# A change to a kernel

A Trainium2 kernel in raw Bass. Each change is traced through the code before it is run; then its result is given, and at the end why.

## The inputs

From the reference program:

~~~python
D_MODEL = 1024
BATCH = 1
SEQ = 2048
DEPTH = 1
GRID_W = 64
D_MIX = 1024
EPS = 1e-6
HG_HEADS = 4
HG_DK = 128
HG_DV = 128
HG_KW = HG_HEADS * HG_DK
HG_VW = HG_HEADS * HG_DV
CHUNK = 64
ATT_HEADS = 8
ATT_KV_HEADS = 2
ATT_DH = 64
ATT_GROUP = ATT_HEADS // ATT_KV_HEADS
ATT_QW = ATT_HEADS * ATT_DH
ATT_KVW = ATT_KV_HEADS * ATT_DH
ROPE_THETA = 10000.0
Q_BLOCK = 128
D_IN = 2 * HG_KW + HG_KW + 2 * HG_VW + ATT_QW + 2 * ATT_KVW
D_FF = -(-8 * D_MODEL // (3 * 256)) * 256
kernel_name = "hybrid_hgrn2_axial_gqa_encoder"
_drawn_inputs = setup_inputs
def setup_inputs(seed: int = 0) -> dict:
    key = jax.random.key(seed)
    ks = jax.random.split(key, 16)
    f32 = jnp.float32
    gain = lambda k, shape: 1.0 + 0.02 * jax.random.normal(k, shape, f32)
    return {
        "x": jax.random.normal(ks[0], (BATCH, SEQ, D_MODEL), f32),
        "norm1_w": gain(ks[1], (DEPTH, D_MODEL)),
        "w_in": jax.random.normal(ks[2], (DEPTH, D_MODEL, D_IN), f32) * D_MODEL ** -0.5,
        "lb_logits": 0.5 * jax.random.normal(ks[3], (2, DEPTH + 1, HG_KW), f32),
        "hg_norm_w": gain(ks[4], (DEPTH, HG_DV)),
        "q_norm_w": gain(ks[5], (DEPTH, ATT_DH)),
        "k_norm_w": gain(ks[6], (DEPTH, ATT_DH)),
        "att_norm_w": gain(ks[7], (DEPTH, ATT_QW)),
        "w_out": jax.random.normal(ks[8], (DEPTH, D_MIX, D_MODEL), f32) * D_MIX ** -0.5,
        "norm2_w": gain(ks[9], (DEPTH, D_MODEL)),
        "w_gate_up": jax.random.normal(ks[10], (DEPTH, D_MODEL, 2 * D_FF), f32) * D_MODEL ** -0.5,
        "w_down": jax.random.normal(ks[11], (DEPTH, D_FF, D_MODEL), f32) * D_FF ** -0.5,
        "final_norm_w": gain(ks[12], (D_MODEL,)),
    }
def setup_inputs(seed=0):
    import zlib
    import numpy as np
    out = dict(_drawn_inputs(seed))
    spreads = {}
    factors = {'lb_logits': 3.491,
     'hg_norm_w': 7.853,
     'q_norm_w': 4.456,
     'k_norm_w': 4.398,
     'att_norm_w': 4.717,
     'norm2_w': 4.733,
     'final_norm_w': 2.893}
    for name, (base, spread) in spreads.items():
        noise = np.random.default_rng([zlib.crc32(name.encode()), seed]).standard_normal(out[name].shape)
        drawn = base * np.exp(spread * noise) if base else spread * noise
        out[name] = jnp.asarray(drawn.astype(out[name].dtype))
    for name, factor in factors.items():
        out[name] = (out[name] * factor).astype(out[name].dtype)
    return out
~~~

## The kernel

This version passes the check below. Parts that the changes do not touch are left out, as marked.

~~~python
import concourse.bass as bass
from concourse import mybir
from contextlib import ExitStack
FP32 = mybir.dt.float32
F32R = mybir.dt.float32r
ACT = mybir.ActivationFunctionType
ALU = mybir.AluOpType
AX = mybir.AxisListType
P = 128
L = 2048
D = 1024
KD = D // P
NT = L // P
BANK = 512
EPS = 1e-6
HG = 4
HGW = HG * P
CHUNK = 64
CPT = P // CHUNK
AH, KVH, DH = 8, 2, 64
GROUP = AH // KVH
AQW, AKW = AH * DH, KVH * DH
NS = AH + KVH
WB = 256
FEATURE_COLS = 3 * HGW
TOKEN_COLS = 2 * HGW + AQW + 2 * AKW
C_I, C_G, C_AQ, C_AK = 0, HGW, 2 * HGW, 2 * HGW + AQW
DFF = 2816
NF = DFF // P
HALF = L // 2
HT = HALF // P
SPLIT = 3
def f32(ap):
    return ap.bitcast(FP32)
def stage_semaphore(nc, sems, name):
    sems.append(nc.alloc_semaphore(name=name))
    return sems[-1]
def stage_block(nc, ctx, sems):
    def clear():
        nc.clear_and_free_semaphores(sems)
# ... lines 41 to 163 stand in the diff
    FU = 2 * TB
    ctx, sems = ExitStack(), []
    with ctx:
        def sb(name, shape, dt=FP32):
            return ctx.enter_context(nc.sbuf_tensor(name, shape, dt))
        def sem(name):
            return stage_semaphore(nc, sems, name)
# ... lines 171 to 191 stand in the diff
        def _(sp):
            def load(b, s):
                sp.dma_start(raw[s][:, :, :], w_cols[:, :, bass.ds(b * WB, WB)]).then_inc(w_arrived[s], 16)
            def load_after_split(b, s):
                sp.wait_ge(w_split, b - 1)
                load(b, s)
            def store_feature(b, with_k):
                for g in range(4):
                    f, half, s = g // 2, g % 2, g % 2
                    tile = 2 * b + f
                    cols = slice(half * 2 * BANK, (half + 1) * 2 * BANK)
                    sp.wait_ge(u_out, b * FU + 2 * g + 2)
                    if not with_k:
                        sp.dma_start(q_scr[tile, :, cols], stage[s][0][:, :]).then_inc(stored[s], 16)
                    else:
                        sp.dma_start(f_scr[bass.ds(tile - HG, 1), :, cols].rearrange("o p t -> (o p) t"),
                                     stage[s][0][:, :]).then_inc(stored[s], 16)
                        sp.dma_start(k_scr[bass.ds(tile - HG, 1), :, cols].rearrange("o p t -> (o p) t"),
                                     stage[s][1][:, :]).then_inc(k_stored[s], 16)
            def store_token(b):
                for g in range(4):
# ... lines 213 to 227 stand in the diff
                    store_feature(2 * i + s, True)
            for b in range(FB, NB):
                if b + 2 < NB:
                    load_after_split(b + 2, b % 2)
                store_token(b)
            for s in range(2):
                sp.wait_ge(stored[s], 16 * 2 * NB)
                sp.wait_ge(k_stored[s], 16 * 2 * (FB - 2))
        @block.gpsimd
        def _(pool):
            def split(b, s, used):
                pool.wait_ge(w_arrived[s], 16 + 8 * (b - s))
                if used is not None:
                    pool.wait_ge(u_done, used)
                pool.sem_inc(w_slot_free, 1)
# ... lines 243 to 248 stand in the diff
                split(2 * i, 0, (2 * i - 1) * FU)
                split(2 * i + 1, 1, 2 * i * FU)
            for b in range(FB + 2, NB):
# ... lines 252 to 263 stand in the diff
                            (lambda k: w_hi[s][:, k, f * P:(f + 1) * P], lambda k: w_lo[s][:, k, f * P:(f + 1) * P]),
                            (lambda k: hT_hi[:, k, cols], lambda k: hT_lo[:, k, cols]), KD).then_inc(u_done, 1)
            def token_block(b, s):
                pe.wait_ge(w_split, b + 1)
                for t in range(NT):
                    pe.wait_ge(u_out, b * NT - FB * (NT - FU) + t - 7)
                    toks = slice(t * P, (t + 1) * P)
                    split_products(
# ... lines 272 to 293 stand in the diff
                    ins.then_inc(act_done, 1)
            def token_units(b, func):
                for t in range(NT):
                    n = unit0(b) + t
# ... lines 298 to 316 stand in the diff
            nc.vector.tensor_max(top, l0, l1).then_inc(lb_step, 1)
            dve.wait_ge(lb_step, 1)
            nc.vector.tensor_sub(l0, l0, top)
            nc.vector.tensor_sub(l1, l1, top).then_inc(lb_step, 1)
            dve.wait_ge(lb_exped, 1)
            nc.vector.tensor_add(total, lb_exp[:, :, 0, :], lb_exp[:, :, 1, :]).then_inc(lb_step, 1)
            dve.wait_ge(lb_step, 3)
            nc.vector.reciprocal(inverse, total).then_inc(lb_step, 1)
            dve.wait_ge(lb_step, 4)
            nc.vector.tensor_mul(lb[:, :].rearrange("p (d h) -> p d h", h=HG), lb_exp[:, :, 0, :],
                                 inverse).then_inc(lb_step, 1)
# ... lines 328 to 339 stand in the diff
                    else:
                        col = bass.ds(tile - HG, 1)
                        nc.vector.tensor_scalar(stage[s][0][:, cols], sig[n % 2][0][:, :], one_less[:, col], lb[:, col],
                                                ALU.mult, ALU.add)
                        if n % 2 == 0:
                            dve.wait_ge(k_stored[s], 32 * (b - 2) + 16 * (g // 2) + 16)
                        nc.vector.tensor_scalar(stage[s][1][:, cols], sig[n % 2][1][:, :], one_less[:, col], None,
                                                ALU.mult).then_inc(u_out, 1)
            def token_units(b, kind, heads):
                for t in range(NT):
                    g = t // 4
                    s, cols = g % 2, slice((t % 4) * WB, (t % 4 + 1) * WB)
                    if kind == "copy":
                        dve.wait_ge(u_done, unit0(b) + t + 1)
                    else:
                        dve.wait_ge(act_done, unit0(b) + t + 1 - 2 * NT)
                    if t % 4 == 0:
                        dve.wait_ge(stored[s], 32 * b + 16 * (g // 2))
                    out = stage[s][0][:, cols]
                    if kind == "copy":
                        nc.vector.tensor_copy(out, ps[t % 8][:, 0:WB]).then_inc(u_out, 1)
                    elif kind == "silu":
                        nc.vector.tensor_mul(out, ps[t % 8][:, 0:WB], sig[t % 2][0][:, 0:WB]).then_inc(u_out, 1)
                    else:
                        n = (heads.stop - heads.start)
                        nc.vector.tensor_copy(out, ps[t % 8][:, 0:WB])
                        nc.vector.tensor_reduce(head_squares[:, t, heads],
                                                sig[t % 2][0][:, 0:n * DH].rearrange("p (h c) -> p h c", c=DH),
# ... lines 368 to 378 stand in the diff
                token_units(FB + b, kind, heads)
def wait_for(eng, sem, value):
    if not isinstance(value, int) or value > 0:
        eng.wait_ge(sem, value)
def pass_waits(eng, steps):
    eng.sem_inc(steps, 1)
def flat(t):
    return t[:, :, :].rearrange("p h t -> p (h t)")
def recurrence(nc, const, forward, o_back, o_squares, q_scr, f_scr, k_scr, tok_scr, mix_scr):
    way = "forward" if forward else "back"
    ctx, sems = ExitStack(), []
    with ctx:
        def sb(name, shape, dt=FP32):
            return [ctx.enter_context(nc.sbuf_tensor(f"{way}_{name}{s}", shape, dt)) for s in range(2)]
        def pb(name, n):
            return [ctx.enter_context(nc.psum_tensor(f"{way}_{name}{s}", [P, BANK], FP32)) for s in range(n)]
        def sem(name):
            return stage_semaphore(nc, sems, f"{way}_{name}")
# ... lines 397 to 403 left out
        o_tile, squares = sb("o_tile", [P, HGW]), sb("o_sq", [P, HGW])
        state = [ctx.enter_context(nc.sbuf_tensor(f"{way}_state{m}", [P, HG, P], FP32)) for m in range(2 * CPT)]
        keep = ctx.enter_context(nc.sbuf_tensor(f"{way}_keep", [P, HG, CHUNK], mybir.dt.int32))
        restart = ctx.enter_context(nc.sbuf_tensor(f"{way}_restart", [P, HG * P], FP32))
# ... lines 408 to 411 left out
        turned, turned_copied = sem("k_turned_psum"), sem("k_turned_ready")
# ... lines 413 to 416 left out
        squared, prepared, zeroed = sem("o_squared"), sem("constants_ready"), sem("constants_zeroed")
# ... lines 418 to 421 left out
        block = stage_block(nc, ctx, sems)
        def first_token(n):
            return n * P if forward else L - P - n * P
# ... lines 425 to 447 left out
        def _(sp):
            def load(tile, here, scr, n, s, used, value):
                wait_for(sp, used, value)
                pass_waits(sp, sp_steps)
                sp.dma_start(tile[s][:, :, :], scr.rearrange("h p t -> p h t")[:, :, bass.ds(first_token(n), P)]).then_inc(here[s], 16)
# ... lines 453 to 484 left out
        def _(pool):
# ... lines 486 to 492 left out
            for c in range(CPT):
                pool.wait_ge(prepared, 1 + c)
                half, sign = keep[c * CHUNK:(c + 1) * CHUNK, :, :], 1 if forward else -1
                nc.gpsimd.affine_select(out=half, in_=half, compare_op=ALU.is_ge, fill=0, base=0,
                                        pattern=[[0, HG], [sign, CHUNK]], channel_multiplier=-sign).then_inc(prepared, 1)
            def gates(n, s):
# ... lines 499 to 657 left out
                    last = nc.tensor.transpose(ps_turn[0][:, h * P:(h + 1) * P], k_out[s][:, h, :], const["ident"][:, :])
# ... lines 659 to 679 left out
def prepare_keys(nc, const, head_squares, head_rstd, rope_sb, k_turned, v_split, k_norm_w, rope, tok_scr):
    ctx, sems = ExitStack(), []
    with ctx:
        def sb(name, shape, dt=FP32):
            return ctx.enter_context(nc.sbuf_tensor(name, shape, dt))
        def sem(name):
            return stage_semaphore(nc, sems, name)
# ... lines 687 to 691 left out
        w_row, root = sb("k_norm_row", [P, DH]), sb("head_root", [P, NT, NS])
        ps = [ctx.enter_context(nc.psum_tensor(f"k_ps{b}", [P, BANK], FP32)) for b in range(8)]
        loaded, v_in, rooted, steps = sem("k_loaded"), sem("v_in"), sem("head_root_ready"), sem("k_steps")
        v_hi_ready, turned, copied = sem("v_hi_ready"), sem("k_turned_done"), sem("k_copied")
        block = stage_block(nc, ctx, sems)
        rows = tok_scr.rearrange("(t p) c -> p t c", p=P)
        @block.sync
        def _(sp):
            sp.dma_start(w_row[:, :], k_norm_w.partition_broadcast(P)).then_inc(loaded, 16)
            for j in range(2):
                sp.dma_start(rope_sb[:, j, :, :], rope[j].rearrange("(t p) c -> p t c", p=P)).then_inc(loaded, 16)
            sp.dma_start(keys[:, :, :, :].rearrange("p t h c -> p t (h c)"), rows[:, :, C_AK:C_AK + AKW]).then_inc(loaded, 16)
            sp.dma_start(values[:, :, :, :].rearrange("p t h c -> p t (h c)"),
                         rows[:, :, C_AK + AKW:TOKEN_COLS]).then_inc(v_in, 16)
        @block.scalar
        def _(act):
            nc.scalar.activation(root[:, :, :], head_squares[:, :, :], ACT.Sqrt, bias=const["eps"][:, :],
                                 scale=1.0 / DH).then_inc(rooted, 1)
            for b in range(8):
                act.wait_ge(turned, b + 1)
                t0 = 4 * (b % 4)
                nc.scalar.activation(k_turned[:, b // 4, t0 * P:(t0 + 4) * P], ps[b][:, :], ACT.Copy).then_inc(copied, 1)
        @block.gpsimd
        def _(pool):
            pool.wait_ge(v_in, 16)
            nc.gpsimd.tensor_copy(v_split[:, :, :, 0:DH], values[:, :, :, :]).then_inc(v_hi_ready, 1)
            pool.wait_ge(v_hi_ready, 1)
            nc.gpsimd.tensor_sub(v_split[:, :, :, DH:2 * DH], values[:, :, :, :], f32(v_split[:, :, :, 0:DH]))
# ... lines 720 to 741 left out
        def _(pe):
            pe.wait_ge(steps, 11)
            for b in range(8):
                for t in range(4):
                    last = nc.tensor.transpose(ps[b][:, t * P:(t + 1) * P],
                                               k_split[:, 4 * (b % 4) + t, b // 4, :, :].rearrange("p a c -> p (a c)"),
                                               const["ident"][:, :])
                last.then_inc(turned, 1)
def attention(nc, const, head_rstd, rope_sb, k_turned, v_split, att_squares, q_norm_w, tok_scr, mix_scr):
    ctx, sems = ExitStack(), []
    with ctx:
        def sb(name, shape, dt=FP32):
            return ctx.enter_context(nc.sbuf_tensor(name, shape, dt))
        def pb(name, banks=1):
            return ctx.enter_context(nc.psum_tensor(name, [P, banks * BANK], FP32))
        def sem(name):
            return stage_semaphore(nc, sems, name)
        NG = AH // GROUP
        SCALE = float(DH) ** -0.5
        w_row = sb("q_norm_row", [P, DH])
# ... lines 762 to 774 left out
        o_sum, o_att, squares = sb("o_sum", [P, GROUP, DH]), sb("o_att", [P, AQW]), sb("att_sq", [P, AQW])
# ... lines 776 to 780 left out
        turned, hi_ready, lo_ready = sem("probs_turned"), sem("probs_hi_ready"), sem("probs_lo_ready")
# ... lines 782 to 784 left out
        o_steps, o_ready, squared, stored = sem("o_sum_ready"), sem("o_att_ready"), sem("att_squared"), sem("att_stored")
        block = stage_block(nc, ctx, sems)
        def fill(t, j, first=False):
# ... lines 788 to 878 left out
            def turn(U, u, j):
                pe.wait_ge(exp_done, 2 * U + j // 2 + 1)
                wait_for(pe, lo_ready, 4 * U + j - 1)
                for c in range(4):
                    ins = nc.tensor.transpose(ps_t[j % 2][:, c * P:(c + 1) * P],
                                              probs[u % 4][:, (4 * j + c) * P:(4 * j + c + 1) * P], const["ident"][:, :])
                ins.then_inc(turned, 1)
# ... lines 886 to 982 left out
            def round_hi(t, u, j):
                U = t * AH + u
                if j == 0 and u % 2 == 0:
                    wait_for(act, multiplied, 4 * t + u // 2 - 1)
                act.wait_ge(turned, 4 * U + j + 1)
                nc.scalar.activation(probs_hi[u // 2 % 2][:, 4 * j:4 * j + 4, u % 2, :],
                                     ps_t[j % 2][:, :].rearrange("p (c q) -> p c q", q=P), ACT.Copy).then_inc(hi_ready, 1)
# ... lines 990 to 1039 left out
            def remainder(U, u, j):
                dve.wait_ge(hi_ready, 4 * U + j + 1)
                hi, lo = (x[u // 2 % 2][:, 4 * j:4 * j + 4, u % 2, :] for x in (probs_hi, probs_lo))
                nc.vector.tensor_sub(lo, ps_t[j % 2][:, :].rearrange("p (c q) -> p c q", q=P), f32(hi)).then_inc(lo_ready, 1)
# ... lines 1044 to 1075 left out
def project_output(nc, const, o_squares, att_squares, x2_squares, hg_norm_w, att_norm_w, w_out, x, tok_scr, mix_scr,
                   x2_scr):
    ctx, sems = ExitStack(), []
    with ctx:
        def sb(name, shape, dt=FP32):
            return ctx.enter_context(nc.sbuf_tensor(name, shape, dt))
        def pair(name, shape, dt=FP32):
            return [sb(f"{name}{s}", shape, dt) for s in range(2)]
        def sem(name):
            return stage_semaphore(nc, sems, name)
        raw = [sb(f"w_out_raw{k}", [P, D]) for k in range(2)]
        w_hi, w_lo = sb("w_out_hi", [P, KD, D], F32R), sb("w_out_lo", [P, KD, D], F32R)
# ... lines 1088 to 1093 left out
        x2, squares = pair("x2", [P, D]), sb("x2_sq", [P, D])
        ps_t = [ctx.enter_context(nc.psum_tensor(f"mix_ps_t{j}", [P, BANK], FP32)) for j in range(2)]
        ps_o = [[ctx.enter_context(nc.psum_tensor(f"x2_ps{s}{j}", [P, BANK], FP32)) for j in range(2)] for s in range(2)]
# ... lines 1097 to 1101 left out
        turned, hi_ready, lo_ready = sem("mix_turned"), sem("mixT_hi_ready"), sem("mixT_lo_ready")
        done, added, squared = sem("x2_product_done"), sem("x2_ready"), sem("x2_squared")
        stored = [sem(f"x2_stored{s}") for s in range(2)]
        ident = const["ident"]
        block = stage_block(nc, ctx, sems)
# ... lines 1107 to 1118 left out
            def load(t, s):
                rows = bass.ds(t * P, P)
                wait_for(sp, gained, 2 * t - 2)
                sp.dma_start(gate[s][:, :], tok_scr[rows, C_G:C_G + HGW]).then_inc(gate_here[s], 16)
                wait_for(sp, normed_ready, 2 * t - 2)
                sp.dma_start(mix[s][:, :], mix_scr[rows, :]).then_inc(mix_here[s], 16)
# ... lines 1125 to 1149 left out
        def _(pool):
            def step(t, s):
                pool.wait_ge(gate_here[s], 8 * (t - s) + 16)
                wait_for(pool, normed_ready, 2 * t - 2)
                nc.gpsimd.tensor_mul(heads(gain[s][:, :]), heads(gate[s][:, :]),
                                     hg_row[:, :].unsqueeze(1).to_broadcast([P, HG, P])).then_inc(gained, 1)
                pool.wait_ge(mix_here[s], 8 * (t - s) + 16)
                rstd = o_rstd[:, bass.ds(t, 1), :].rearrange("p o h -> p (o h)")
                nc.gpsimd.tensor_mul(heads(scaled[s][:, :]), heads(mix[s][:, 0:HGW]),
                                     rstd.unsqueeze(2).to_broadcast([P, HG, P])).then_inc(gained, 1)
            pool.wait_ge(rows_here, 32)
            pool.wait_ge(rstds, 2)
            steps(pool, step)
# ... lines 1163 to 1168 left out
            def round_hi(t, s):
                wait_for(act, done, t - 1)
                for j in range(2):
                    act.wait_ge(turned, 2 * t + j + 1)
                    nc.scalar.activation(m_hi[s][:, 4 * j:4 * j + 4, :], ps_t[j][:, :].rearrange("p (k t) -> p k t", t=P),
                                         ACT.Copy).then_inc(hi_ready, 1)
# ... lines 1175 to 1206 left out
            def remainder(t, s):
                for j in range(2):
                    dve.wait_ge(hi_ready, 2 * t + j + 1)
                    nc.vector.tensor_sub(m_lo[s][:, 4 * j:4 * j + 4, :], ps_t[j][:, :].rearrange("p (k t) -> p k t", t=P),
                                         f32(m_hi[s][:, 4 * j:4 * j + 4, :])).then_inc(lo_ready, 1)
# ... lines 1212 to 1239 left out
            def turn(t, s):
                pe.wait_ge(normed_ready, 2 * t + 2)
                for j in range(2):
                    wait_for(pe, lo_ready, 2 * t + j - 1)
                    for k in range(4 * j, 4 * j + 4):
                        last = nc.tensor.transpose(ps_t[j][:, (k % 4) * P:(k % 4 + 1) * P],
                                                   normed[s][:, k * P:(k + 1) * P], ident[:, :])
                    last.then_inc(turned, 1)
# ... lines 1248 to 1268 left out
def feed_forward(nc, const, half, x2_squares, w2_row, final_row, w_gate_up, w_down, x2_scr, out):
    NP = NF // 2
    TB = HALF // BANK
    YB = HT * D // BANK
    ctx, sems = ExitStack(), []
    with ctx:
        def sb(name, shape, dt=FP32):
            return ctx.enter_context(nc.sbuf_tensor(f"{name}_{half}", shape, dt))
        def pair(name, shape, dt=FP32):
            return [sb(f"{name}{s}", shape, dt) for s in range(2)]
        def pb(name, n):
            return [ctx.enter_context(nc.psum_tensor(f"{name}{j}_{half}", [P, BANK], FP32)) for j in range(n)]
        def sem(name):
            return stage_semaphore(nc, sems, f"{name}_{half}")
        y = sb("y", [P, HT, D])
        hT_hi, hT_lo = sb("h2T_hi", [P, KD, HALF], F32R), sb("h2T_lo", [P, KD, HALF], F32R)
# ... lines 1285 to 1289 left out
        root, rstd = sb("x2_root", [P, HT]), sb("x2_rstd", [P, HT])
# ... lines 1291 to 1293 left out
        h2_ready, turned, hi_ready, lo_ready = sem("h2_ready"), sem("h2_turned"), sem("h2T_hi_ready"), sem("h2T_lo_ready")
# ... lines 1295 to 1300 left out
        stored = sem("out_stored")
# ... lines 1302 to 1305 left out
        block = stage_block(nc, ctx, sems)
# ... lines 1307 to 1343 left out
        def _(act):
# ... lines 1345 to 1357 left out
            def round_act(f, s, i):
                wait_for(act, down_done, YB * i)
                for tb in range(TB):
                    cols = slice(tb * BANK, (tb + 1) * BANK)
                    act.wait_ge(activated, TB * f + tb + 1)
                    nc.scalar.activation(act_hi[s][:, cols], act_f[:, cols], ACT.Copy).then_inc(act_rounded, 1)
            nc.scalar.activation(root[:, :], x2_squares[:, tile0:tile0 + HT], ACT.Sqrt, bias=const["eps"][:, :],
                                 scale=1.0 / D).then_inc(rooted, 1)
# ... lines 1366 to 1392 left out
            nc.scalar.activation(y_root[:, :], y_total[:, :], ACT.Sqrt, bias=const["eps"][:, :],
                                 scale=1.0 / D).then_inc(y_rooted, 1)
        @block.vector
        def _(dve):
# ... lines 1397 to 1400 left out
            for t in range(HT + 1):
# ... lines 1402 to 1406 left out
                if t >= 1:
                    for j in range(2):
                        cols = (slice(None), slice(4 * j, 4 * j + 4), slice((t - 1) * P, t * P))
# ... lines 1410 to 1419 left out
            def remainder(f, s):
                for tb in range(TB):
                    cols = slice(tb * BANK, (tb + 1) * BANK)
                    dve.wait_ge(act_rounded, TB * f + tb + 1)
                    nc.vector.tensor_sub(act_lo[s][:, cols], act_f[:, cols], f32(act_hi[s][:, cols])).then_inc(act_ready, 1)
            def add(i):
                for n in range(YB):
                    t, cols = n // 2, slice((n % 2) * BANK, (n % 2 + 1) * BANK)
# ... lines 1428 to 1445 left out
            for t in range(HT):
                nc.vector.scalar_tensor_tensor(out=y[:, t, :], in0=y[:, t, :], scalar=y_rstd[:, t:t + 1],
                                               in1=final_row[:, :], op0=ALU.mult, op1=ALU.mult).then_inc(out_ready, 1)
        @block.tensor
        def _(pe):
            for t in range(HT):
                pe.wait_ge(h2_ready, t + 1)
                for j in range(2):
                    if t >= 2:
                        pe.wait_ge(lo_ready, 2 * t + j - 3)
                    for k in range(4 * j, 4 * j + 4):
                        last = nc.tensor.transpose(ps_y[2 * (t % 2) + j][:, (k % 4) * P:(k % 4 + 1) * P],
                                                   h2[t % 2][:, k * P:(k + 1) * P], const["ident"][:, :])
                    last.then_inc(turned, 1)
            def gate_up(f, s):
                pe.wait_ge(gu_ready, f + 1)
                for tb in range(TB):
                    cols = slice(tb * BANK, (tb + 1) * BANK)
                    for a, ps in ((0, ps_g), (1, ps_u)):
                        wait_for(pe, activated, TB * (f - 1) + tb + 1)
                        split_products(nc, ps[tb][:, :], (lambda k: gu_hi[s][:, k, a, :], lambda k: gu_lo[s][:, k, a, :]),
                                       (lambda k: hT_hi[:, k, cols], lambda k: hT_lo[:, k, cols]), KD).then_inc(gated, 1)
            def down(i):
                pe.wait_ge(d_ready, i + 1)
                pe.wait_ge(act_ready, 2 * TB * (i + 1))
                for n in range(YB):
                    t, cols = n // 2, slice((n % 2) * BANK, (n % 2 + 1) * BANK)
                    toks = slice(t * P, (t + 1) * P)
                    wait_for(pe, y_added, YB * i + n - 3)
                    split_products(nc, ps_y[n % 4][:, :], (lambda a: act_hi[a][:, toks], lambda a: act_lo[a][:, toks]),
                                   (lambda a: d_hi[:, a, cols], lambda a: d_lo[:, a, cols]), 2).then_inc(down_done, 1)
            pe.wait_ge(lo_ready, 2 * HT)
# ... lines 1478 to 1484 left out
            with pe.Fori(2, NP) as i:
                pair_of_tiles(i)
            down(NP - 1)
def load_rows(nc, rows):
    ctx, sems = ExitStack(), []
    with ctx:
        rows_here = stage_semaphore(nc, sems, "final_rows_here")
        block = stage_block(nc, ctx, sems)
        @block.sync
        def _(sp):
            for tile, weights in rows:
                sp.dma_start(tile[:, :], weights.partition_broadcast(P)).then_inc(rows_here, 16)
            sp.wait_ge(rows_here, 16 * len(rows))
def encoder_layer(nc, out, x, norm1_w, w_in, lb_logits, hg_norm_w, q_norm_w, k_norm_w, att_norm_w, w_out, norm2_w,
                  w_gate_up, w_down, final_norm_w, rope):
    ctx = ExitStack()
    with ctx:
        def sb(name, shape, dt=FP32):
            return ctx.enter_context(nc.sbuf_tensor(name, shape, dt))
        def scratch(name, shape):
            return nc.dram_tensor(name, shape, FP32, kind="Internal").ap()
        q_scr, f_scr, k_scr = scratch("q_scr", (HG, P, L)), scratch("f_scr", (2 * HG, P, L)), scratch("k_scr", (2 * HG, P, L))
        tok_scr, mix_scr, x2_scr = scratch("tok_scr", (L, TOKEN_COLS)), scratch("mix_scr", (L, D)), scratch("x2_scr", (L, D))
        const = {"ident": sb("ident", [P, P]), "eps": sb("eps", [P, 1])}
# ... lines 1509 to 1516 stand in the diff
        with nc.sbuf_tensor("k_turned", [P, KVH, L], F32R) as k_turned, \
                nc.sbuf_tensor("v_split", [P, NT, KVH, 2 * DH], F32R) as v_split, \
                nc.sbuf_tensor("rope_sb", [P, 2, NT, DH // 2], FP32) as rope_sb:
            prepare_keys(nc, const, head_squares, head_rstd, rope_sb, k_turned, v_split, k_norm_w[0], rope, tok_scr)
            attention(nc, const, head_rstd, rope_sb, k_turned, v_split, att_squares, q_norm_w[0], tok_scr, mix_scr)
        project_output(nc, const, o_squares, att_squares, x2_squares, hg_norm_w[0], att_norm_w[0], w_out[0], x[0],
                       tok_scr, mix_scr, x2_scr)
        w2_row, final_row = sb("norm2_row", [P, D]), sb("final_row", [P, D])
        load_rows(nc, [(w2_row, norm2_w[0]), (final_row, final_norm_w)])
        for half in range(2):
            feed_forward(nc, const, half, x2_squares, w2_row, final_row, w_gate_up[0], w_down[0], x2_scr, out[0])
_INS = ["x", "norm1_w", "w_in", "lb_logits", "hg_norm_w", "q_norm_w", "k_norm_w", "att_norm_w", "w_out", "norm2_w",
        "w_gate_up", "w_down", "final_norm_w"]
def kernel(**inputs):
    import numpy as _np
# ... lines 1532 to 1543 left out
    for name in _INS + ["rope"]:
        a = arrays[f"in_{name}_dram"]
        args[name] = nc.dram_tensor(f"in_{name}_dram", a.shape, _mybir.dt.from_np(a.dtype), kind="ExternalInput").ap()
# ... lines 1547 to 1550 left out
~~~

## The check

Each version is built for the chip and then run in the instruction-level simulator with its race detector on. The run must end, and the outputs must be finite and agree with the reference within bounds. A version can fail by a data race, a semaphore race, a deadlock, NaN or inf, wrong values, a read of memory that it has not written, or a refusal by the build. The simulator fills memory that was never written with NaN and refuses most reads of bytes that still belong to an earlier tile.

## Change 1, to the kernel above

~~~diff
--- before.py
+++ after.py
@@ -41,123 +41,16 @@
         nc.all_engine_barrier()
     ctx.callback(clear)
     return ctx.enter_context(nc.Block())
-def split_products(nc, out, stationary, moving, steps):
+def split_products(nc, out, stationary, moving, steps, part=None):
     (s_hi, s_lo), (m_hi, m_lo) = stationary, moving
-    for k in range(steps):
+    for k in part or range(steps):
         nc.tensor.matmul(out, s_hi(k), m_hi(k), start=(k == 0), stop=False)
         nc.tensor.matmul(out, s_hi(k), m_lo(k), start=False, stop=False)
         last = nc.tensor.matmul(out, s_lo(k), m_hi(k), start=False, stop=(k == steps - 1))
     return last
 def load_columns(rows):
     return rows.rearrange("(k p) n -> p k n", p=P)
-def normalise_input(nc, const, hT_hi, hT_lo, x, norm1_w):
-    ctx, sems = ExitStack(), []
-    with ctx:
-        def sb(name, shape, dt=FP32):
-            return ctx.enter_context(nc.sbuf_tensor(name, shape, dt))
-        def sem(name):
-            return stage_semaphore(nc, sems, name)
-        x_tile = [sb(f"x_tile{s}", [P, D]) for s in range(2)]
-        h_tile = [sb(f"h_tile{s}", [P, D]) for s in range(2)]
-        squares = sb("squares", [P, D])
-        w_row = sb("norm1_row", [P, D])
-        total = [sb(f"x_total{s}", [P, 1]) for s in range(2)]
-        root = [sb(f"x_root{s}", [P, 1]) for s in range(2)]
-        rstd = [sb(f"x_rstd{s}", [P, 1]) for s in range(2)]
-        turned = [[ctx.enter_context(nc.psum_tensor(f"h_turned{s}{j}", [P, BANK], FP32)) for j in range(2)]
-                  for s in range(2)]
-        x_in = [sem(f"x_in{s}") for s in range(2)]
-        w_in_s = sem("norm1_in")
-        const_ready, zeroed = sem("const_ready"), sem("ident_zeroed")
-        total_ready, root_ready, rstd_ready = sem("x_total_ready"), sem("x_root_ready"), sem("x_rstd_ready")
-        h_ready, h_turned, hi_ready, lo_ready = sem("h_ready"), sem("h_turned"), sem("hT_hi_ready"), sem("hT_lo_ready")
-        ident, eps = const["ident"], const["eps"]
-        block = stage_block(nc, ctx, sems)
-        @block.gpsimd
-        def _(pool):
-            nc.gpsimd.memset(ident[:, :], 0.0).then_inc(zeroed, 1)
-            nc.gpsimd.memset(eps[:, :], EPS).then_inc(const_ready, 1)
-            pool.wait_ge(zeroed, 1)
-            nc.gpsimd.affine_select(out=ident[:, :], in_=ident[:, :], compare_op=ALU.not_equal, fill=1.0, base=0,
-                                    pattern=[[-1, P]], channel_multiplier=1).then_inc(const_ready, 1)
-        @block.sync
-        def _(sp):
-            sp.dma_start(w_row[:, :], norm1_w.partition_broadcast(P)).then_inc(w_in_s, 16)
-            for s in range(2):
-                sp.dma_start(x_tile[s][:, :], x[s * P:(s + 1) * P, :]).then_inc(x_in[s], 16)
-            with sp.Fori(1, NT // 2) as i:
-                for s in range(2):
-                    sp.wait_ge(h_ready, 2 * i + s - 1)
-                    sp.dma_start(x_tile[s][:, :], x[bass.ds(i * 2 * P + s * P, P), :]).then_inc(x_in[s], 16)
-        @block.scalar
-        def _(act):
-            def statistics(i, s):
-                act.wait_ge(x_in[s], 16 * i + 16)
-                nc.scalar.activation(squares[:, :], x_tile[s][:, :], ACT.Square,
-                                     accum_out=total[s][:, :]).then_inc(total_ready, 1)
-                act.wait_ge(total_ready, 2 * i + s + 1)
-                nc.scalar.activation(root[s][:, :], total[s][:, :], ACT.Sqrt, bias=eps[:, :],
-                                     scale=1.0 / D).then_inc(root_ready, 1)
-            def round_hi(n, s, t0):
-                act.wait_ge(h_turned, n)
-                for j in range(2):
-                    nc.scalar.activation(hT_hi[:, 4 * j:4 * j + 4, bass.ds(t0, P)],
-                                         turned[s][j][:, :].rearrange("p (k t) -> p k t", t=P),
-                                         ACT.Copy).then_inc(hi_ready, 1)
-            act.wait_ge(const_ready, 2)
-            statistics(0, 0)
-            statistics(0, 1)
-            round_hi(1, 0, 0)
-            with act.Fori(1, NT // 2) as i:
-                statistics(i, 0)
-                round_hi(2 * i, 1, i * 2 * P - P)
-                statistics(i, 1)
-                round_hi(2 * i + 1, 0, i * 2 * P)
-            round_hi(NT, 1, L - P)
-        @block.vector
-        def _(dve):
-            def scale(i, s, first):
-                n = 2 * i + s + 1
-                dve.wait_ge(root_ready, n)
-                nc.vector.reciprocal(rstd[s][:, :], root[s][:, :]).then_inc(rstd_ready, 1)
-                if not first:
-                    dve.wait_ge(h_turned, 2 * i + s - 1)
-                dve.wait_ge(rstd_ready, n)
-                nc.vector.scalar_tensor_tensor(out=h_tile[s][:, :], in0=x_tile[s][:, :], scalar=rstd[s][:, :],
-                                               in1=w_row[:, :], op0=ALU.mult, op1=ALU.mult).then_inc(h_ready, 1)
-            def remainder(n, s, t0):
-                for j in range(2):
-                    dve.wait_ge(hi_ready, 2 * n - 1 + j)
-                    nc.vector.tensor_sub(hT_lo[:, 4 * j:4 * j + 4, bass.ds(t0, P)],
-                                         turned[s][j][:, :].rearrange("p (k t) -> p k t", t=P),
-                                         f32(hT_hi[:, 4 * j:4 * j + 4, bass.ds(t0, P)])).then_inc(lo_ready, 1)
-            dve.wait_ge(w_in_s, 16)
-            scale(0, 0, True)
-            scale(0, 1, True)
-            remainder(1, 0, 0)
-            with dve.Fori(1, NT // 2) as i:
-                scale(i, 0, False)
-                remainder(2 * i, 1, i * 2 * P - P)
-                scale(i, 1, False)
-                remainder(2 * i + 1, 0, i * 2 * P)
-            remainder(NT, 1, L - P)
-        @block.tensor
-        def _(pe):
-            def turn(i, s, first):
-                pe.wait_ge(h_ready, 2 * i + s + 1)
-                if not first:
-                    pe.wait_ge(lo_ready, 4 * i + 2 * s - 2)
-                for k in range(KD):
-                    last = nc.tensor.transpose(turned[s][k // 4][:, (k % 4) * P:(k % 4 + 1) * P],
-                                               h_tile[s][:, k * P:(k + 1) * P], ident[:, :])
-                last.then_inc(h_turned, 1)
-            pe.wait_ge(const_ready, 2)
-            turn(0, 0, True)
-            turn(0, 1, True)
-            with pe.Fori(1, NT // 2) as i:
-                turn(i, 0, False)
-                turn(i, 1, False)
-def project_input(nc, head_squares, hT_hi, hT_lo, w_in, lb_logits, q_scr, f_scr, k_scr, tok_scr):
+def project_input(nc, const, head_squares, hT_hi, hT_lo, x, norm1_w, w_in, lb_logits, q_scr, f_scr, k_scr, tok_scr):
     FB = FEATURE_COLS // WB
     NB = (FEATURE_COLS + TOKEN_COLS) // WB
     TB = L // BANK
@@ -171,21 +64,38 @@
         raw = [sb(f"w_raw{s}", [P, KD, WB]) for s in range(2)]
         w_hi = [sb(f"w_hi{s}", [P, KD, WB], F32R) for s in range(2)]
         w_lo = [sb(f"w_lo{s}", [P, KD, WB], F32R) for s in range(2)]
-        sig = [[sb(f"sig{s}{j}", [P, BANK]) for j in range(2)] for s in range(2)]
+        sig_negative = sb("sig_negative", [P, 2 * BANK])
+        sig = [[sb(f"sig{s}", [P, BANK]), sig_negative[:, s * BANK:(s + 1) * BANK]] for s in range(2)]
         stage = [[sb(f"stage{s}{j}", [P, 2 * BANK]) for j in range(2)] for s in range(2)]
         logits, lb_exp = sb("lb_logits_sb", [P, 2, 2, HG]), sb("lb_exp", [P, 2, 2, HG])
         lb_work = sb("lb_work", [P, 3, 2, HG])
         lb, one_less = sb("lb", [P, 2 * HG]), sb("one_less_lb", [P, 2 * HG])
+        x_tile, squares = [stage[s][1] for s in range(2)], sig_negative
+        h_tile = [raw[1][:, s * KD // 2:(s + 1) * KD // 2, :].rearrange("p k n -> p (k n)") for s in range(2)]
+        w_row = sb("norm1_row", [P, D])
+        total, root, rstd = ([sb(f"x_{name}{s}", [P, 1]) for s in range(2)] for name in ("total", "root", "rstd"))
+        ident, eps = const["ident"], const["eps"]
         ps = [ctx.enter_context(nc.psum_tensor(f"u_ps{b}", [P, BANK], FP32)) for b in range(8)]
         w_arrived = [sem(f"w_arrived{s}") for s in range(2)]
         w_hi_ready, w_split, w_slot_free = sem("w_hi_ready"), sem("w_split"), sem("w_slot_free")
         u_done, act_done, u_out = sem("u_done"), sem("u_act_done"), sem("u_out")
         stored = [sem(f"stored{s}") for s in range(2)]
         k_stored = [sem(f"k_stored{s}") for s in range(2)]
+        x_in, w_row_in = [sem(f"x_in{s}") for s in range(2)], sem("norm1_in")
+        const_ready, zeroed = sem("const_ready"), sem("ident_zeroed")
+        total_ready, root_ready, rstd_ready = sem("x_total_ready"), sem("x_root_ready"), sem("x_rstd_ready")
+        h_ready, h_turned, hi_ready, lo_ready = sem("h_ready"), sem("h_turned"), sem("hT_hi_ready"), sem("hT_lo_ready")
+        half_turned = sem("h_half_turned")
         lb_in, lb_step, lb_exped = sem("lb_in"), sem("lb_step"), sem("lb_exped")
         w_cols = load_columns(w_in)
         tok_rows = tok_scr.rearrange("(g t p) c -> g p t c", t=4, p=P)
         block = stage_block(nc, ctx, sems)
+        turned = ps[6:8]
+        def first_units(t):
+            units = [(t // 4 - 1) * 2 + t % 4 // 2] if t >= 4 and t % 2 else []
+            return units + ([FU - 2, FU - 1] if t == NT - 1 else [])
+        def token_part(ap, t):
+            return ap[:, :, t * P:(t + 1) * P]
         def unit0(b):
             return b * FU if isinstance(b, int) and b < FB else FB * FU + (b - FB) * NT
         @block.sync
@@ -213,15 +123,28 @@
                     sp.wait_ge(u_out, unit0(b) + 4 * g + 4)
                     sp.dma_start(tok_rows[g, :, :, (b - FB) * WB:(b - FB + 1) * WB],
                                  stage[g % 2][0][:, :].rearrange("p (t c) -> p t c", t=4)).then_inc(stored[g % 2], 16)
+            sp.dma_start(w_row[:, :], norm1_w.partition_broadcast(P)).then_inc(w_row_in, 16)
+            for t in range(NT):
+                if t >= 2:
+                    sp.wait_ge(h_ready, t - 1)
+                sp.dma_start(x_tile[t % 2][:, :], x[t * P:(t + 1) * P, :]).then_inc(x_in[t % 2], 16)
+                if t == 1:
+                    load(0, 0)
+            def store_first(half):
+                for f in range(2):
+                    sp.wait_ge(u_out, 4 * half + 3 + f)
+                    sp.dma_start(q_scr[f, :, half * 2 * BANK:(half + 1) * 2 * BANK], stage[f][0][:, :]).then_inc(stored[f], 16)
+            store_first(0)
+            sp.wait_ge(h_turned, NT)
+            load(1, 1)
             for j in range(2):
                 for d in range(2):
                     sp.dma_start(logits[:, d, j, :], lb_logits[d, j, :].rearrange("(h p) -> p h", p=P),
                                  allow_slow_non_contiguous=True).then_inc(lb_in, 16)
-            load(0, 0)
-            load(1, 1)
-            for b in range(2):
-                load_after_split(b + 2, b)
-                store_feature(b, False)
+            load_after_split(2, 0)
+            store_first(1)
+            load_after_split(3, 1)
+            store_feature(1, False)
             with sp.Fori(1, FB // 2) as i:
                 for s in range(2):
                     load_after_split(2 * i + s + 2, s)
@@ -243,6 +166,11 @@
                 nc.gpsimd.tensor_copy(w_hi[s][:, :, :], raw[s][:, :, :]).then_inc(w_hi_ready, 1)
                 pool.wait_ge(w_hi_ready, b + 1)
                 nc.gpsimd.tensor_sub(w_lo[s][:, :, :], raw[s][:, :, :], f32(w_hi[s][:, :, :])).then_inc(w_split, 1)
+            nc.gpsimd.memset(ident[:, :], 0.0).then_inc(zeroed, 1)
+            nc.gpsimd.memset(eps[:, :], EPS).then_inc(const_ready, 1)
+            pool.wait_ge(zeroed, 1)
+            nc.gpsimd.affine_select(out=ident[:, :], in_=ident[:, :], compare_op=ALU.not_equal, fill=1.0, base=0,
+                                    pattern=[[-1, P]], channel_multiplier=1).then_inc(const_ready, 1)
             split(0, 0, None)
             split(1, 1, None)
             with pool.Fori(1, FB // 2 + 1) as i:
@@ -252,12 +180,11 @@
                 split(b, b % 2, unit0(b - 1))
         @block.tensor
         def _(pe):
-            def feature_block(b, s, first):
+            def feature_block(b, s):
                 pe.wait_ge(w_split, b + 1)
                 for f in range(2):
                     for tb in range(TB):
-                        if not first:
-                            pe.wait_ge(u_out, b * FU + TB * f + tb - 7)
+                        pe.wait_ge(u_out, b * FU + TB * f + tb - 7)
                         cols = slice(tb * BANK, (tb + 1) * BANK)
                         split_products(
                             nc, ps[TB * f + tb][:, :],
@@ -272,22 +199,49 @@
                         nc, ps[t % 8][:, 0:WB],
                         (lambda k: hT_hi[:, k, toks], lambda k: hT_lo[:, k, toks]),
                         (lambda k: w_hi[s][:, k, :], lambda k: w_lo[s][:, k, :]), KD).then_inc(u_done, 1)
-            feature_block(0, 0, True)
-            feature_block(1, 1, False)
+            def turn(t):
+                pe.wait_ge(h_ready, t + 1)
+                for j in range(2):
+                    if t >= 1:
+                        pe.wait_ge(lo_ready, 2 * t - 1 + j)
+                    for k in range(4 * j, 4 * j + 4):
+                        last = nc.tensor.transpose(turned[j][:, (k % 4) * P:(k % 4 + 1) * P],
+                                                   h_tile[t % 2][:, k * P:(k + 1) * P], ident[:, :])
+                    if j == 0:
+                        last.then_inc(half_turned, 1)
+                last.then_inc(h_turned, 1)
+            pe.wait_ge(const_ready, 2)
+            for t in range(4):
+                turn(t)
+            pe.wait_ge(w_split, 1)
+            for n in range(FU):
+                tb, f = n // 2, n % 2
+                cols = slice(tb * BANK, (tb + 1) * BANK)
+                pe.wait_ge(lo_ready, 8 * (tb + 1))
+                for half in range(2):
+                    last = split_products(
+                        nc, ps[n][:, :],
+                        (lambda k: w_hi[0][:, k, f * P:(f + 1) * P], lambda k: w_lo[0][:, k, f * P:(f + 1) * P]),
+                        (lambda k: hT_hi[:, k, cols], lambda k: hT_lo[:, k, cols]), KD,
+                        range(half * KD // 2, (half + 1) * KD // 2))
+                    if half == 1:
+                        last.then_inc(u_done, 1)
+                    if tb < TB - 1:
+                        turn(4 * tb + 4 + 2 * f + half)
+            feature_block(1, 1)
             with pe.Fori(1, FB // 2) as i:
-                feature_block(2 * i, 0, False)
-                feature_block(2 * i + 1, 1, False)
+                feature_block(2 * i, 0)
+                feature_block(2 * i + 1, 1)
             with pe.Fori(FB // 2, NB // 2) as i:
                 token_block(2 * i, 0)
                 token_block(2 * i + 1, 1)
             token_block(NB - 1, (NB - 1) % 2)
         @block.scalar
         def _(act):
-            def feature_units(b, both, first):
+            def feature_units(b, both):
                 for n in range(FU):
                     act.wait_ge(u_done, b * FU + n + 1)
-                    if not first or n >= 2:
-                        act.wait_ge(u_out, b * FU + n - 1)
+                    act.wait_ge(u_out, b * FU + n - 1)
                     ins = nc.scalar.activation(sig[n % 2][0][:, :], ps[n][:, :], ACT.Sigmoid)
                     if both:
                         ins = nc.scalar.activation(sig[n % 2][1][:, :], ps[n][:, :], ACT.Sigmoid, scale=-1.0)
@@ -298,19 +252,68 @@
                     act.wait_ge(u_done, n + 1)
                     act.wait_ge(u_out, n - 1)
                     nc.scalar.activation(sig[t % 2][0][:, 0:WB], ps[t % 8][:, 0:WB], func).then_inc(act_done, 1)
+            def statistics(t):
+                s = t % 2
+                act.wait_ge(x_in[s], 16 * (t // 2) + 16)
+                nc.scalar.activation(squares[:, :], x_tile[s][:, :], ACT.Square,
+                                     accum_out=total[s][:, :]).then_inc(total_ready, 1)
+                act.wait_ge(total_ready, t + 1)
+                nc.scalar.activation(root[s][:, :], total[s][:, :], ACT.Sqrt, bias=eps[:, :],
+                                     scale=1.0 / D).then_inc(root_ready, 1)
+            act.wait_ge(const_ready, 2)
+            statistics(0)
+            for t in range(NT):
+                if t + 1 < NT:
+                    statistics(t + 1)
+                for j in range(2):
+                    if j == 0:
+                        act.wait_ge(half_turned, t + 1)
+                    else:
+                        act.wait_ge(h_turned, t + 1)
+                    nc.scalar.activation(token_part(hT_hi[:, 4 * j:4 * j + 4, :], t),
+                                         turned[j][:, :].rearrange("p (k t) -> p k t", t=P), ACT.Copy).then_inc(hi_ready, 1)
+                for n in first_units(t):
+                    act.wait_ge(u_done, n + 1)
+                    if n >= 2:
+                        act.wait_ge(u_out, n - 1)
+                    nc.scalar.activation(sig[n % 2][0][:, :], ps[n][:, :], ACT.Sigmoid).then_inc(act_done, 1)
             act.wait_ge(lb_step, 2)
             nc.scalar.activation(lb_exp[:, :, :, :], logits[:, :, :, :], ACT.Exp).then_inc(lb_exped, 1)
-            feature_units(0, False, True)
-            feature_units(1, False, False)
+            feature_units(1, False)
             with act.Fori(1, FB // 2) as i:
-                feature_units(2 * i, True, False)
-                feature_units(2 * i + 1, True, False)
+                feature_units(2 * i, True)
+                feature_units(2 * i + 1, True)
             for b in range(FB + 2, FB + 4):
                 token_units(b, ACT.Sigmoid)
             for b in range(FB + 4, NB):
                 token_units(b, ACT.Square)
         @block.vector
         def _(dve):
+            def scale(t):
+                s = t % 2
+                dve.wait_ge(root_ready, t + 1)
+                nc.vector.reciprocal(rstd[s][:, :], root[s][:, :]).then_inc(rstd_ready, 1)
+                if t >= 2:
+                    dve.wait_ge(h_turned, t - 1)
+                dve.wait_ge(rstd_ready, t + 1)
+                nc.vector.scalar_tensor_tensor(out=h_tile[s], in0=x_tile[s][:, :], scalar=rstd[s][:, :],
+                                               in1=w_row[:, :], op0=ALU.mult, op1=ALU.mult).then_inc(h_ready, 1)
+            dve.wait_ge(w_row_in, 16)
+            scale(0)
+            for t in range(NT):
+                if t + 1 < NT:
+                    scale(t + 1)
+                for j in range(2):
+                    dve.wait_ge(hi_ready, 2 * t + 1 + j)
+                    nc.vector.tensor_sub(token_part(hT_lo[:, 4 * j:4 * j + 4, :], t),
+                                         turned[j][:, :].rearrange("p (k t) -> p k t", t=P),
+                                         f32(token_part(hT_hi[:, 4 * j:4 * j + 4, :], t))).then_inc(lo_ready, 1)
+                for n in first_units(t):
+                    f, half, cols = n % 2, n // 4, slice((n // 2 % 2) * BANK, (n // 2 % 2 + 1) * BANK)
+                    dve.wait_ge(act_done, n + 1)
+                    if half == 1 and n // 2 % 2 == 0:
+                        dve.wait_ge(stored[f], 16)
+                    nc.vector.tensor_mul(stage[f][0][:, cols], ps[n][:, :], sig[f][0][:, :]).then_inc(u_out, 1)
             l0, l1 = logits[:, :, 0, :], logits[:, :, 1, :]
             top, total, inverse = (lb_work[:, j, :, :] for j in range(3))
             dve.wait_ge(lb_in, 64)
@@ -328,12 +331,12 @@
             dve.wait_ge(lb_step, 5)
             nc.vector.tensor_scalar(one_less[:, :], lb[:, :], -1.0, 1.0, ALU.mult, ALU.add).then_inc(lb_step, 1)
             dve.wait_ge(lb_step, 6)
-            def feature_units(b, gates, first):
+            def feature_units(b, gates):
                 for n in range(FU):
                     g, tile = n // 2, 2 * b + n // TB
                     s, cols = g % 2, slice((n % 2) * BANK, (n % 2 + 1) * BANK)
                     dve.wait_ge(act_done, b * FU + n + 1)
-                    if n % 2 == 0 and (not first or g >= 2):
+                    if n % 2 == 0:
                         dve.wait_ge(stored[s], 32 * b + 16 * (g // 2))
                     if not gates:
                         nc.vector.tensor_mul(stage[s][0][:, cols], ps[n][:, :], sig[n % 2][0][:, :]).then_inc(u_out, 1)
@@ -368,11 +371,10 @@
                                                 AX.X, ALU.add).then_inc(u_out, 1)
             for s in range(2):
                 dve.sem_inc(k_stored[s], 16)
-            feature_units(0, False, True)
-            feature_units(1, False, False)
+            feature_units(1, False)
             with dve.Fori(1, FB // 2) as i:
-                feature_units(2 * i, True, False)
-                feature_units(2 * i + 1, True, False)
+                feature_units(2 * i, True)
+                feature_units(2 * i + 1, True)
             for b, kind, heads in [(0, "copy", None), (1, "copy", None), (2, "silu", None), (3, "silu", None),
                                    (4, "squares", slice(0, 4)), (5, "squares", slice(4, 8)),
                                    (6, "squares", slice(8, 10))]:
@@ -1509,8 +1511,8 @@
         head_squares, head_rstd = sb("head_squares", [P, NT, NS]), sb("head_rstd", [P, NT, NS])
         o_squares, att_squares, x2_squares = sb("o_squares", [P, NT, HG]), sb("att_squares", [P, NT]), sb("x2_squares", [P, NT])
         with nc.sbuf_tensor("hT_hi", [P, KD, L], F32R) as hT_hi, nc.sbuf_tensor("hT_lo", [P, KD, L], F32R) as hT_lo:
-            normalise_input(nc, const, hT_hi, hT_lo, x[0], norm1_w[0])
-            project_input(nc, head_squares, hT_hi, hT_lo, w_in[0], lb_logits, q_scr, f_scr, k_scr, tok_scr)
+            project_input(nc, const, head_squares, hT_hi, hT_lo, x[0], norm1_w[0], w_in[0], lb_logits, q_scr, f_scr,
+                          k_scr, tok_scr)
         with nc.sbuf_tensor("o_back", [P, NT, HGW], FP32) as o_back:
             for forward in (False, True):
                 recurrence(nc, const, forward, o_back, o_squares, q_scr, f_scr, k_scr, tok_scr, mix_scr)
~~~

### Trace

1. Hunks in order.
 - `split_products` gains `part`. `normalise_input` goes, with its pools, four PSUM banks and semaphores. `project_input` gains `const`, `x`, `norm1_w`.
 - Buffers: `sig_negative` replaces two `sig` tiles. `x_tile` is `stage[s][1]`, `squares` is `sig_negative`, `h_tile` is halves of `raw[1]`. `w_row`, six [P,1] tiles, eleven semaphore names and `turned = ps[6:8]` are new.
 - Sync: x loads, `load(0, 0)` at t=1, `store_first`, and `load(1, 1)` after `h_turned`.
 - Pool: builds `ident` and `eps` before the splits.
 - Tensor: `turn(t)`, and block 0 in units of (tb, f) with transposes between half products.
 - Scalar and vector: statistics, scale, round and remainder loops, with block 0 units at `first_units(t)`; the `first` arguments go.
 - The caller makes one call.

2. Space. The new `w_row` is near the limit, so bytes per partition: hT 131072, raw 16384, w_hi and w_lo 32768, sig 4096+4096, stage 16384, `w_row` 4096; sum 208896. Outer tiles: ident 512, eps 4, head_squares and head_rstd 1280, the squares 256+64+64; sum 2180. The lb tiles are 64+64+96+32+32 = 288 and the statistics tiles 24. Total 211388. The Trainium skill's SBUF page gives 224 KiB less 16 KiB, about 208 KiB. About 1.4 KiB is left; padding seven 4-byte tiles to 32 adds 196. PSUM stays at eight banks.

3. Names and shapes. `h_tile[s]` takes k 0:4 or 4:8 of 256 columns, contiguous 1024 = D. `x_tile` is [P, 1024], and `squares` is [P, 1024]. In the vector function `top, total, inverse =` makes `total` local; does `scale` read it? No, it reads `root`, `rstd`, `x_tile` and `w_row`. `statistics` sits in the scalar function and sees the outer `total`. All operands start at partition 0, and the remainder takes one PSUM input, as the PSUM page requires.

4. Accumulation. `part or range(steps)` gives 0..3 and then 4..7; `start` holds only at k=0 and `stop` only at k=7. Between halves come transposes into ps[6] and ps[7]. Could their start flag clear the open group's bits? The PSUM page limits the clear to the bank containing the output, and the open groups with turns between are units 0 to 5 in ps[0] to ps[5]. Units 6 and 7 (tb=3) have no turns, and wait `lo_ready` 32, so both readers of ps[6] and ps[7] have finished.

5. Transposes. Inside the units `4 * tb + 4 + 2 * f + half` gives 4,5 for n=0; 6,7 for n=1; 8,9 for n=2; 14,15 for n=5. With the first four, each tile turns once. Bank j for tile t waits `lo_ready` 2t-1+j, which is exactly the remainder of (t-1, j). Scalar reads bank 0 after `half_turned` t+1 and bank 1 after `h_turned` t+1; vector reads after `hi_ready` 2t+1+j. Thus a bank never has two engines on it. Matmuls complete in program order by the tensor page, so the counts mean what they say.

6. Operands of block 0. Unit n waits `lo_ready` 8(tb+1): 8 covers tiles 0..3, 32 covers all. A remainder follows its rounding, so hT_hi is covered too. `w_split` 1 covers w_hi and w_lo of slot 0, since the pool waits `w_hi_ready` before the subtraction. Later tiles written meanwhile are other token columns. `ident` is covered by `const_ready` 2, from the memset of eps and the select; the select follows `zeroed`.

7. Reuse of x and h. The load of tile t≥2 waits `h_ready` t-1, hence scale(t-2) is done; that scale followed `root_ready`, hence the Square and the Sqrt are done. `x_in[s]` has one load in flight, and statistics(4) wants 16*2+16 = 48, the third load of slot 0. `root[s]` is rewritten only after a load that followed its last reader. `total[s]` and `squares` are guarded by scalar's own `total_ready` wait. The reciprocal's write of `rstd[s]` follows that same chain, and its read waits `rstd_ready`. scale(t) writes h_tile after `h_turned` t-1, turn(t-2).

8. Does `load(1, 1)` overwrite h_tile too soon? `sp.wait_ge(h_turned, NT)` precedes it, so every transpose has read raw[1]. `stage[s][1]` next receives k values in block 2, from vector, after all its scales. `sig_negative` is next written by scalar in block 2, after the statistics completed.

9. Units out. first_units: t=5 gives 0, t=7 gives 1, 9 gives 2, 11 gives 3, 13 gives 4, 15 gives 5,6,7. So `u_out` order is n order. Unit n holds tile f=n%2, token bank n//2, matching `ps[n]`. Units 0 and 2 fill stage[0][0] columns 0:512 and 512:1024; store half 0 waits 3 for f=0 and 4 for f=1. Units 4 and 5 wait `stored[f]` 16 before overwriting. The second half waits 7 and 8. Each stored[f] reaches 32, as block 1 wants with `32 * b`: 32 at g=0,1 and 48 at g=2,3. The increments never overlap on one semaphore, because the second store follows the wait on the first.

10. Block 1 and sig. Scalar unit n≥2 waits `u_out` n-1, so unit n-2 has released sig[n%2][0]. In block 1 n=0 waits 7, unit 6 drained; n=1 waits 8. The tensor engine at block 1 unit n waits `u_out` n+1, and ps[n] was drained by unit n. Removing `first` is right since block 1 already waited.

11. Is there a cycle? First trips: turn(3) needs scale(3), run at vector t=2, which needs `h_turned` 2. Unit 0 needs remainder(3), which needs statistics(4) to have been issued; its load waits `h_ready` 3. Weights come from `load(0, 0)` at t=1. No cycle there.

12. Middle: vector at t=5 waits `act_done` 1, scalar waits `u_done` 1; unit 0 finishes before turn(5), so it is met. turn(7) needs scale(7) at vector t=6, after that unit; met. At t=13 unit 4 needs `stored[0]` 16. Sync must first pass the load of x 15, which waits `h_ready` 14, given by scale(13) at vector t=12; then `u_out` 3, given at t=9, and f=1 wants 4, given at t=11. Met.

13. Last: turn(15) needs scale(15) at vector t=14, after unit 4 at t=13, whose `u_done` 5 came before turn(13). Scalar at t=15 takes units 5,6,7. Unit 6 needs `lo_ready` 32 from vector's remainder(15), which precedes vector's unit waits; scalar's `u_out` 5 then follows unit 4. Afterwards sync issues load 1, logits, load 2 (`w_split` 1), store_first(1), load 3 (`w_split` 2). Pool split(1) needs only load 1; split(2) wants `u_done` 8. Vector's `lb_in` 64 and scalar's `lb_step` 2 come after both loops. No cycle.

14. Weighing. Each reuse has a wait with the right count. The riskiest access is the load into raw[1] over h_tile, closed by `sp.wait_ge(h_turned, NT)`; after it come the units in ps[6] and ps[7], closed by `lo_ready` 32. The residual doubt is the narrow SBUF margin. The forecast is a pass.

Verdict before the run: it passes the check (chance of passing: 90 in 100).

### Result

The version passed the check.

## Why change 1 passed

A near version deadlocked:

~~~text
DeadlockException: Deadlock detected!
simulate(): machine quiescent with 9 timeline(s) still parked — deadlock:
  Core 0: SP waits for PE, PE waits for DVE, DVE waits for SP.
  The program has branches, so an instruction said to be still to come may never run.
  Core 0: SP is stuck at I-91 (DMACopy, kernel.py:104): h_turned (Sem121) is 15 and must be >= 16. PE I-703 (Matmult, kernel.py:206) would add 1, but comes 8 instructions after I-694, where PE is stuck.
  Core 0: PE is stuck at I-694 (EventSemaphore, just before kernel.py:206): h_ready (Sem120) is 15 and must be >= 16. DVE I-3367 (TensorScalarPtr, kernel.py:297) would add 1, but comes 3 instructions after I-3362, where DVE is stuck.
[cut]
~~~

From that version to this one:

~~~diff
--- before.py
+++ after.py
@@ -131,4 +131,11 @@
                 if t == 1:
                     load(0, 0)
+            def store_first(half):
+                for f in range(2):
+                    sp.wait_ge(u_out, 4 * half + 3 + f)
+                    sp.dma_start(q_scr[f, :, half * 2 * BANK:(half + 1) * 2 * BANK], stage[f][0][:, :]).then_inc(stored[f], 16)
+            store_first(0)
+            sp.wait_ge(h_turned, NT)
+            load(1, 1)
             for j in range(2):
                 for d in range(2):
@@ -136,10 +143,5 @@
                                  allow_slow_non_contiguous=True).then_inc(lb_in, 16)
             load_after_split(2, 0)
-            sp.wait_ge(h_turned, NT)
-            load(1, 1)
-            for half in range(2):
-                for f in range(2):
-                    sp.wait_ge(u_out, 4 * half + 3 + f)
-                    sp.dma_start(q_scr[f, :, half * 2 * BANK:(half + 1) * 2 * BANK], stage[f][0][:, :]).then_inc(stored[f], 16)
+            store_first(1)
             load_after_split(3, 1)
             store_feature(1, False)
~~~

The riskiest place is the vector wait at t=13. There unit 4 reuses `stage[0][0]` behind `dve.wait_ge(stored[f], 16)`, and `scale(15)` comes only at t=14. So `h_ready` cannot reach 16, nor `h_turned` 16, until the sync queue has issued the first-half store from `stage[0][0]`.

This version calls `store_first(0)` before `sp.wait_ge(h_turned, NT)`. Those stores need `u_out` 3 and 4, given at t=9 and t=11. The last x load needs `h_ready` 14, given at t=12. All come before the wait at t=13, so nothing turns back on itself.

The near version placed all four stores after that wait. Its message shows SP at `h_turned` 15 of 16, PE at `h_ready` 15 of 16, and DVE stuck shortly before the increment that PE needs and waiting for SP. The message does not print DVE's own wait. The code leaves only `stored[0]` 16: `h_ready` 15 puts DVE between `scale(14)` and `scale(15)`, and that is the one wait there on a semaphore that SP's queue raises.

The rule is from the code: a queue stands at its first unmet wait. The wait must still precede `load(1, 1)`, because `h_tile` is `raw[1]`; dropping it is not run.

On a chip. No chip run of this version is shown, and a pass in the simulator leaves that open.

The trace in hindsight. The forecast was right. Step 12 decided it: it found that `stored[0]` 16 is needed at t=13 and followed the stores back to `u_out` 3 and 4 and `h_ready` 14. Step 13 then put `scale(15)` after unit 4.

Step 14 ranks the overwrite of `h_tile` first; the near run broke on the order of the stores, which step 12 had closed.

Step 1 is false in "eleven semaphore names": the diff adds twelve, from `x_in` to `half_turned`, or thirteen semaphores with the pair in `x_in`.

Step 2's sum of 211388 bytes recounts correctly, and the pass settles its doubt about space in this build.

To carry over. When a phase is merged into a loop that reuses a staging buffer, check that the store freeing the buffer is issued on its queue before any wait whose count depends on the buffer's next writer.
